# A change to a kernel

A Trainium2 kernel in Tile. Each change is traced through the code before it is run; then its result is given, and at the end why.

## The inputs

From the reference program:

~~~python
D_MODEL = 1024
BATCH = 1
SEQ = 2048
DEPTH = 2
N_MEM = 256
BLOCK_Q = 128
MIX_WIDTH = D_MODEL
MEM_WIDTH = D_MODEL // 4
MAIN_WIDTH = MIX_WIDTH - MEM_WIDTH
MEM_HEADS = 4
MEM_DIM = MEM_WIDTH // MEM_HEADS
MLA_V = 64
MLA_HEADS = MAIN_WIDTH // MLA_V
MLA_NOPE = 64
MLA_ROPE = 32
MLA_QK = MLA_NOPE + MLA_ROPE
Q_LORA = 384
KV_LORA = 256
ROPE_THETA = 10000.0
MAX_POS_OFFSET = 4096
FOX_DIM = 64
FOX_HEADS = MAIN_WIDTH // FOX_DIM
EPS = 1e-6
N_A = (DEPTH + 1) // 2
N_B = DEPTH // 2
A_IN = Q_LORA + KV_LORA + MLA_ROPE + MEM_WIDTH + MIX_WIDTH
B_IN = 3 * MAIN_WIDTH + FOX_HEADS + MEM_WIDTH + MIX_WIDTH
kernel_name = "hybrid_mla_fox_memory_trunk"
_drawn_inputs = setup_inputs
def setup_inputs(seed: int = 0) -> dict:
    key = jax.random.key(seed)
    ks = jax.random.split(key, 16)
    f32 = jnp.float32
    def nrm(k, shape, fan_in):
        return jax.random.normal(k, shape, f32) * (fan_in ** -0.5)
    def gain(k, shape):
        return 1.0 + 0.01 * jax.random.normal(k, shape, f32)
    x = jax.random.normal(ks[0], (BATCH, SEQ, D_MODEL), f32)
    mem = jax.random.normal(ks[1], (BATCH, N_MEM, D_MODEL), f32)
    positions = (jax.random.randint(ks[2], (BATCH, 1), 0, MAX_POS_OFFSET, dtype=jnp.int32)
                 + jnp.arange(SEQ, dtype=jnp.int32)[None, :])
    return {
        "x": x,
        "mem": mem,
        "positions": positions,
        "norm_pre": gain(ks[3], (DEPTH, D_MODEL)),
        "norm_post": gain(ks[4], (DEPTH, D_MODEL)),
        "mem_norm": gain(ks[5], (D_MODEL,)),
        "w_mem_kv": nrm(ks[6], (DEPTH, D_MODEL, 2 * MEM_WIDTH), D_MODEL),
        "w_out": nrm(ks[7], (DEPTH, MIX_WIDTH, D_MODEL), MIX_WIDTH),
        "w_in_a": nrm(ks[8], (N_A, D_MODEL, A_IN), D_MODEL),
        "q_norm_a": gain(ks[9], (N_A, Q_LORA)),
        "kv_norm_a": gain(ks[10], (N_A, KV_LORA)),
        "w_q_up_a": nrm(ks[11], (N_A, Q_LORA, MLA_HEADS * MLA_QK), Q_LORA),
        "w_kv_up_a": nrm(ks[12], (N_A, KV_LORA, MLA_HEADS * (MLA_NOPE + MLA_V)), KV_LORA),
        "w_in_b": nrm(ks[13], (N_B, D_MODEL, B_IN), D_MODEL),
        "b_f": jax.random.uniform(ks[14], (N_B, FOX_HEADS), f32, 1.0, 4.0),
    }
def setup_inputs(seed=0):
    import zlib
    import numpy as np
    out = dict(_drawn_inputs(seed))
    spreads = {}
    factors = {'norm_pre': 3.072,
     'norm_post': 5.169,
     'mem_norm': 6.571,
     'q_norm_a': 7.62,
     'kv_norm_a': 4.515}
    for name, (base, spread) in spreads.items():
        noise = np.random.default_rng([zlib.crc32(name.encode()), seed]).standard_normal(out[name].shape)
        drawn = base * np.exp(spread * noise) if base else spread * noise
        out[name] = __import__('jax').numpy.asarray(drawn.astype(out[name].dtype))
    for name, factor in factors.items():
        out[name] = (out[name] * factor).astype(out[name].dtype)
    return out
~~~

## The kernel

This version passes the check below. Parts that the changes do not touch are left out, as marked.

~~~python
import math
from contextlib import ExitStack
import numpy as np
import concourse.bass as bass
import concourse.bass_isa as bass_isa
import concourse.tile as tile
from concourse import mybir
from concourse._compat import with_exitstack
F32 = mybir.dt.float32
F32R = mybir.dt.float32r
F16 = mybir.dt.float16
BF16 = mybir.dt.bfloat16
I32 = mybir.dt.int32
AF = mybir.ActivationFunctionType
ALU = mybir.AluOpType
AX = mybir.AxisListType
PSUM = bass.MemoryType.PSUM
DRAM = bass.MemoryType.DRAM
P = 128
D = 1024
S = 2048
NT = S // P
KC = D // P
G = 512
NG = S // G
HEADS = 12
DH = 64
NOPE = 64
ROPE = 32
QK = NOPE + ROPE
QL = 384
KVL = 256
NMEM = 256
MEMW = 256
# ... lines 35 to 40 stand in the diff
B_Q, B_K, B_V, B_F, B_QM, B_GATE = 0, 768, 1536, 2304, 2316, 2572
class Trunk:
    def __init__(self, tc, ins, out):
        self.tc, self.nc, self.i, self.out = tc, tc.nc, ins, out
        self.alt = 0
    def hi(self, eng, out, in_, scale=1.0):
        nc = self.nc
        if eng == "act":
            nc.scalar.activation(out, in_, AF.Copy, scale=scale)
        elif eng == "dve":
            if isinstance(scale, float) and scale == 1.0:
                nc.vector.tensor_copy(out, in_)
            else:
                nc.vector.tensor_scalar(out, in_, scale, None, op0=ALU.mult)
        else:
            nc.gpsimd.tensor_scalar(out, in_, scale, 0.0, op0=ALU.mult, op1=ALU.add)
    def lo(self, eng, out, in_, hi, scale=1.0):
        nc = self.nc
        e = nc.vector if eng == "dve" else nc.gpsimd
        if hi.dtype == F32R:
            hi = hi.bitcast(F32)
        if isinstance(scale, float) and scale == 1.0:
            e.tensor_tensor(out=out, in0=in_, in1=hi, op=ALU.subtract)
        else:
            e.scalar_tensor_tensor(out=out, in0=in_, scalar=scale, in1=hi, op0=ALU.mult, op1=ALU.subtract)
    def evac(self, out, in_):
        self.alt ^= 1
        if self.alt:
            self.nc.scalar.activation(out, in_, AF.Copy)
        else:
            self.nc.vector.tensor_copy(out, in_)
    def rstd(self, pool, ssq, n, width, bufs=None):
        nc = self.nc
        v = pool.tile([P, width], F32, name="rs_v", tag="rs_v", bufs=bufs)
        s = pool.tile([P, width], F32, name="rs_s", tag="rs_s", bufs=bufs)
        r = pool.tile([P, width], F32, name="rs_r", tag="rs_r", bufs=bufs)
        t = pool.tile([P, width], F32, name="rs_t", tag="rs_t", bufs=bufs)
        o = pool.tile([P, width], F32, name="rs_o", tag="rs_o", bufs=bufs)
        nc.vector.tensor_scalar(v, ssq, 1.0 / n, EPS, op0=ALU.mult, op1=ALU.add)
        nc.scalar.activation(s, v, AF.Sqrt)
        nc.vector.reciprocal(r, s)
        nc.vector.tensor_tensor(out=t, in0=r, in1=r, op=ALU.mult)
        nc.vector.tensor_tensor(out=t, in0=t, in1=v, op=ALU.mult)
        nc.vector.tensor_scalar(t, t, -0.5, 1.5, op0=ALU.mult, op1=ALU.add)
        nc.vector.tensor_tensor(out=o, in0=r, in1=t, op=ALU.mult)
        return o
    def mm3(self, out, pairs, start=True, stop=True):
        nc = self.nc
        n = len(pairs)
        for i, (a, b) in enumerate(pairs):
            nc.tensor.matmul(out, lhsT=a, rhs=b, start=start and i == 0, stop=stop and i == n - 1)
    def constants(self, ctx):
        tc, nc, i = self.tc, self.nc, self.i
        cp = ctx.enter_context(tc.tile_pool(name="consts", bufs=1))
        self.cp = cp
        idf = cp.tile([P, P], F32, name="idf")
        nc.gpsimd.memset(idf, 0.0)
        nc.gpsimd.affine_select(out=idf, in_=idf, compare_op=ALU.not_equal, fill=1.0, base=0,
                                pattern=[[-1, P]], channel_multiplier=1)
        idr = cp.tile([P, P], F32R, name="idr")
        nc.vector.tensor_copy(idr, idf)
        idb = cp.tile([P, P], BF16, name="idb")
        nc.vector.tensor_copy(idb, idf)
        mqk = cp.tile([P, P], BF16, name="mqk")
        nc.gpsimd.memset(mqk, 0.0)
        nc.gpsimd.affine_select(out=mqk, in_=mqk, compare_op=ALU.is_ge, fill=NEG, base=0,
                                pattern=[[-1, P]], channel_multiplier=1)
        mkq = cp.tile([P, P], BF16, name="mkq")
        nc.gpsimd.memset(mkq, 0.0)
        nc.gpsimd.affine_select(out=mkq, in_=mkq, compare_op=ALU.is_ge, fill=NEG, base=0,
                                pattern=[[1, P]], channel_multiplier=-1)
        ones = cp.tile([P, P], F32, name="ones")
        nc.gpsimd.memset(ones, 1.0)
        self.idf, self.idr, self.idb, self.mqk, self.mkq, self.ones = idf, idr, idb, mqk, mkq, ones
        dp = ctx.enter_context(tc.tile_pool(name="scratch", bufs=1, space=DRAM))
        self.dp = dp
        self.qs = [dp.tile([P, S], F32, name=f"qs{c}") for c in range(6)]
        self.ks = [dp.tile([P, S], F32, name=f"ks{c}") for c in range(6)]
# ... lines 119 to 125 left out
        self.fr = dp.tile([HEADS, 1 + 2 * NG, S], F32R, name="frd")
        self.vs = [dp.tile([S, HEADS * DH], F32, name=f"vs{l}") for l in range(2)]
        self.qms = [[dp.tile([P, S], F32, name=f"qms{l}_{c}") for c in range(2)] for l in range(2)]
        self.gs = [[dp.tile([P, S], F32, name=f"gs{l}_{c}") for c in range(KC)] for l in range(2)]
        self.kms = [[dp.tile([P, NMEM], F32, name=f"kms{l}_{c}") for c in range(2)] for l in range(2)]
# ... lines 131 to 134 left out
    def norm_t(self, pools, src, gain, hi_out, lo_out, sizes=D):
        nc = self.nc
        xp, sp, pp = pools
# ... lines 138 to 145 left out
        for half in range(2):
            pt = pp.tile([P, 4, P], F32, name="npt", tag="npt")
            for j in range(4):
                c = half * 4 + j
                nc.tensor.transpose(pt[:, j, :], xn[:, c * P:(c + 1) * P], self.idf)
            h = hi_out[:, half * 4:half * 4 + 4, :]
            self.hi("act", h, pt)
            self.lo("dve", lo_out[:, half * 4:half * 4 + 4, :], pt, h)
    def mem_kv(self):
        tc, nc, i = self.tc, self.nc, self.i
        with tc.tile_pool(name="mk", bufs=1) as mp, tc.tile_pool(name="mkx", bufs=2) as xp, \
             tc.tile_pool(name="mks", bufs=2) as sp, \
             tc.tile_pool(name="mkp", bufs=2, space=PSUM) as pp, \
             tc.tile_pool(name="mkp2", bufs=2, space=PSUM) as p2:
# ... lines 160 to 166 left out
            for l in range(2):
# ... lines 168 to 171 left out
                for c in range(KC):
                    self.hi("pool", wh[:, c, :], w[:, c, :])
                    self.lo("dve", wl[:, c, :], w[:, c, :], wh[:, c, :])
# ... lines 175 to 192 left out
    def rope_tables(self, tp, pp):
# ... lines 194 to 206 left out
        two_pi = 2.0 * math.pi
        parts, rest = [], two_pi
        for bits in (5, 13, 21):
            c = math.floor(rest * 2.0 ** bits) / 2.0 ** bits
            parts.append(c)
            rest -= c
        parts.append(float(np.float32(rest)))
        magic = 1.5 * 2.0 ** 23
        pi = float(np.nextafter(np.float32(math.pi), np.float32(0.0)))
        for g in range(NG):
# ... lines 217 to 222 left out
            for which, dst in (("cos", self.cos), ("sin", self.sin)):
# ... lines 224 to 232 left out
                if which == "cos":
                    nc.vector.tensor_scalar(r, r, math.pi / 2, None, op0=ALU.add)
# ... lines 235 to 238 left out
                else:
                    nc.scalar.activation(o, r, AF.Sin, scale=col[:, 1:2])
                nc.sync.dma_start(out=dst[:, sl], in_=o)
    def chunk_w(self, wp, wsrc, cols, eng_lo="pool"):
        nc = self.nc
        n = sum(b - a for a, b in cols)
        w = wp.tile([P, KC, P], F32, name="cw", tag="cw")
        off = 0
        for a, b in cols:
            nc.sync.dma_start(out=w[:, :, off:off + b - a], in_=wsrc[:, a:b].rearrange("(c p) n -> p c n", p=P))
            off += b - a
# ... lines 250 to 252 left out
        self.lo(eng_lo, wl[:, :, 0:n], w[:, :, 0:n], wh[:, :, 0:n])
        return wh, wl, n
    def proj_chunk(self, wp, stp, pp, wsrc, cols, hn, sink):
        wh, wl, n = self.chunk_w(wp, wsrc, cols)
        st = stp.tile([P, S], F32, name="pst", tag="pst")
        for g in range(NG):
# ... lines 259 to 271 left out
    def prologue(self, hp, src, l):
        tc, nc, i = self.tc, self.nc, self.i
        hn = []
        for g in range(NG):
            hh = hp.tile([P, KC, G], F32R, name=f"hh{g}")
            hl = hp.tile([P, KC, G], F32R, name=f"hl{g}")
            hn.append((hh, hl))
        with tc.tile_pool(name="prx", bufs=2) as xp, tc.tile_pool(name="prs", bufs=3) as sp, \
             tc.tile_pool(name="prp", bufs=3, space=PSUM) as pp, tc.tile_pool(name="prg", bufs=1) as gp:
# ... lines 281 to 287 left out
    def proj_a(self):
        tc, nc, i = self.tc, self.nc, self.i
        w = i["w_in_a"][0]
        with tc.tile_pool(name="hn", bufs=1) as hp:
            hn = self.prologue(hp, lambda t: i["x"][0, t * P:(t + 1) * P, :], 0)
            with tc.tile_pool(name="pw", bufs=2) as wp, tc.tile_pool(name="pst", bufs=2) as stp, \
                 tc.tile_pool(name="rt", bufs=1) as tp, \
                 tc.tile_pool(name="pp", bufs=6, space=PSUM) as pp:
# ... lines 296 to 318 left out
    def up_a(self):
        tc, nc, i = self.tc, self.nc, self.i
        with tc.tile_pool(name="uw", bufs=1) as up, tc.tile_pool(name="uwr", bufs=2) as rp, \
             tc.tile_pool(name="uc", bufs=2) as cpool, tc.tile_pool(name="us", bufs=2) as sp, \
             tc.tile_pool(name="ust", bufs=3) as stp, \
             tc.tile_pool(name="upp", bufs=5, space=PSUM) as pp, tc.tile_pool(name="ups", bufs=1, space=PSUM) as pss, \
             tc.tile_pool(name="upv", bufs=2, space=PSUM) as pv:
# ... lines 326 to 332 left out
            W = {}
            for nm, n, kc in (("qn", 768, 3), ("qr", 384, 3), ("qs", 384, 3), ("kn", 768, 2), ("kv", 768, 2)):
                W[nm] = [(up.tile([P, n], F32R, name=f"w{nm}h{c}"), up.tile([P, n], F32R, name=f"w{nm}l{c}"))
                         for c in range(kc)]
            hr = ROPE // 2
            for c in range(3):
                w = rp.tile([P, HEADS, QK], F32, name="uwq", tag="uw")
                nc.sync.dma_start(out=w.rearrange("p h d -> p (h d)"), in_=i["w_q_up_a"][0, c * P:(c + 1) * P, :])
                for nm, segs, d in (("qn", ((0, NOPE, 0),), NOPE), ("qr", ((NOPE, ROPE, 0),), ROPE),
                                    ("qs", ((NOPE + hr, hr, 0), (NOPE, hr, hr)), ROPE)):
                    h, lo = (x.rearrange("p (h d) -> p h d", d=d) for x in W[nm][c])
                    for a, n, o in segs:
                        self.hi("act", h[:, :, o:o + n], w[:, :, a:a + n])
                        self.lo("dve" if nm != "qs" else "pool", lo[:, :, o:o + n], w[:, :, a:a + n], h[:, :, o:o + n])
            for c in range(2):
                w = rp.tile([P, HEADS, NOPE + DH], F32, name="uwk", tag="uw")
                nc.sync.dma_start(out=w.rearrange("p h d -> p (h d)"), in_=i["w_kv_up_a"][0, c * P:(c + 1) * P, :])
                for nm, a in (("kn", 0), ("kv", NOPE)):
                    h, lo = (x.rearrange("p (h d) -> p h d", d=DH) for x in W[nm][c])
                    self.hi("pool", h, w[:, :, a:a + DH])
                    self.lo("dve", lo, w[:, :, a:a + DH], h)
            for g in range(NG):
# ... lines 355 to 360 left out
                for c in range(5):
                    self.hi("act", ch[:, c, :], c32[:, c, :], scale=gq[:, c:c + 1])
                    self.lo("dve", cl[:, c, :], c32[:, c, :], ch[:, c, :], scale=gq[:, c:c + 1])
                rs = []
                for nm, lo_c, hi_c, n in (("q", 0, 3, QL), ("k", 3, 5, KVL)):
                    acc = sp.tile([P, G], F32, name="uacc" + nm, tag="uacc" + nm, bufs=1)
                    nc.gpsimd.tensor_tensor(out=acc, in0=c32[:, lo_c, :], in1=c32[:, lo_c, :], op=ALU.mult)
                    for c in range(lo_c + 1, hi_c):
                        t = sp.tile([P, G], F32, name="usq", tag="usq")
                        nc.gpsimd.tensor_tensor(out=t, in0=c32[:, c, :], in1=c32[:, c, :], op=ALU.mult)
                        nc.gpsimd.tensor_tensor(out=acc, in0=acc, in1=t, op=ALU.add)
                    ps = pss.tile([P, G], F32, name="uss", tag="uss")
                    nc.tensor.matmul(ps, lhsT=self.ones, rhs=acc, start=True, stop=True)
                    v = self.rstd(sp, ps, n, G, bufs=1)
                    r = sp.tile([P, G], F32, name="ur" + nm, tag="ur" + nm)
                    nc.gpsimd.tensor_scalar(r, v, 1.0, 0.0, op0=ALU.mult, op1=ALU.add)
                    rs.append(r)
# ... lines 378 to 382 left out
                def up_mm(nm, m, lo_c):
                    ps = pp.tile([P, G], F32, name="upp", tag="upp")
                    prs = []
                    for c in range(len(W[nm])):
                        h, lo = W[nm][c]
                        ms = slice(m * P, (m + 1) * P)
                        prs += [(h[:, ms], ch[:, lo_c + c, :]), (h[:, ms], cl[:, lo_c + c, :]), (lo[:, ms], ch[:, lo_c + c, :])]
# ... lines 390 to 396 left out
                for m in range(3):
                    pr = up_mm("qr", m, 0)
# ... lines 399 to 411 left out
                for t in range(4):
# ... lines 413 to 418 left out
                    for n in range(2):
# ... lines 420 to 422 left out
                        for c in range(2):
                            h, lo = W["kv"][c]
                            prs += [(ch[:, 3 + c, tsl], h[:, ns]), (ch[:, 3 + c, tsl], lo[:, ns]), (cl[:, 3 + c, tsl], h[:, ns])]
                        self.mm3(ps, prs)
                        nc.scalar.activation(st[:, ns], ps, AF.Copy, scale=rt)
                    nc.sync.dma_start(out=self.vs[0][g * G + t * P:g * G + (t + 1) * P, :], in_=st)
    def proj_b(self):
# ... lines 430 to 432 left out
        with tc.tile_pool(name="hn", bufs=1) as hp, tc.tile_pool(name="fl", bufs=1) as fp:
            hn = self.prologue(hp, lambda t: self.h1[t], 1)
            fl = fp.tile([P, NT, HEADS], F32, name="flog")
            with tc.tile_pool(name="vw", bufs=2) as wp, tc.tile_pool(name="vst", bufs=3) as stp, \
                 tc.tile_pool(name="vpp", bufs=6, space=PSUM) as pp:
                for ch in range(3):
# ... lines 439 to 443 left out
                    for c in range(KC):
                        self.hi("pool", wh[:, c], wr[:, c])
                        self.lo("pool" if ch else "dve", wl[:, c], wr[:, c], wh[:, c])
                    for t in range(NT):
                        hh, hl = hn[t // 4]
                        o = slice((t % 4) * P, (t % 4) * P + P)
                        ps = pp.tile([P, VW], F32, name="vps", tag="vps")
                        self.mm3(ps, [pr for c in range(KC) for pr in (
                            (hh[:, c, o], wh[:, c]), (hh[:, c, o], wl[:, c]), (hl[:, c, o], wh[:, c]))])
                        nv = min(VW, HEADS * DH - ch * VW)
                        st = stp.tile([P, VW], F32, name="vst", tag="vst")
                        self.evac(st[:, 0:nv], ps[:, 0:nv])
                        nc.sync.dma_start(out=self.vs[1][t * P:(t + 1) * P, ch * VW:ch * VW + nv], in_=st[:, 0:nv])
                        if nv < VW:
                            nc.vector.tensor_copy(fl[:, t, :], ps[:, nv:VW])
            with tc.tile_pool(name="pw", bufs=2) as wp, tc.tile_pool(name="pst", bufs=2) as stp, \
                 tc.tile_pool(name="ft", bufs=1) as tp, tc.tile_pool(name="pp", bufs=5, space=PSUM) as pp, \
                 tc.tile_pool(name="fpp", bufs=2, space=PSUM) as fpp:
                for c in range(6):
                    self.proj_plain(wp, stp, pp, w, B_K + c * P, self.kbs[c], hn)
                    if c == 0:
                        self.forget(tp, fpp, fl)
                for c in range(6):
                    self.proj_plain(wp, stp, pp, w, B_Q + c * P, self.qbs[c], hn)
                for c in range(2):
                    self.proj_plain(wp, stp, pp, w, B_QM + c * P, self.qms[1][c], hn)
                for c in range(KC):
                    self.proj_gate(wp, stp, pp, w, B_GATE + c * P, self.gs[1][c], hn)
    def forget(self, tp, fpp, fl):
        nc, i = self.nc, self.i
        bf = tp.tile([P, HEADS], F32, name="fbf")
        self.bcast_row(bf, i["b_f"][0])
        nf = NT * HEADS
        z = tp.tile([P, NT, HEADS], F32, name="fz")
        nc.vector.tensor_tensor(out=z, in0=fl, in1=bf[:, None, :].to_broadcast([P, NT, HEADS]), op=ALU.add)
        a = tp.tile([P, NT, HEADS], F32, name="fa")
        nc.vector.tensor_scalar(a, z, -1.0, None, op0=ALU.mult)
        nc.vector.tensor_tensor(out=a, in0=a, in1=z, op=ALU.min)
        e = tp.tile([P, NT, HEADS], F32, name="fe")
        nc.scalar.activation(e, a, AF.Exp)
        nc.scalar.activation(e, e, AF.Ln, bias=1.0)
        nc.vector.tensor_scalar(z, z, 0.0, None, op0=ALU.min)
        lf = tp.tile([P, NT, HEADS], F32, name="flf")
        nc.vector.tensor_tensor(out=lf, in0=z, in1=e, op=ALU.subtract)
        cum = tp.tile([P, NT, HEADS], F32, name="fcum")
        nc.vector.memset(cum[:, 0, :], 0.0)
        for t in range(1, NT):
            nc.vector.tensor_tensor(out=cum[:, t, :], in0=cum[:, t - 1, :], in1=lf[:, t - 1, :], op=ALU.add)
        tri = tp.tile([P, P], F32, name="ftri")
        nc.gpsimd.memset(tri, 1.0)
        nc.gpsimd.affine_select(out=tri, in_=tri, compare_op=ALU.is_ge, fill=0.0, base=0,
                                pattern=[[1, P]], channel_multiplier=-1)
        F = tp.tile([HEADS, S], F32, name="fF")
        for g in range(NG):
            ps = fpp.tile([HEADS, G], F32, name="fps", tag="fps")
            for j in range(4):
                t = g * 4 + j
                o = ps[:, j * P:(j + 1) * P]
                nc.tensor.matmul(o, lhsT=lf[:, t, :], rhs=tri, start=True, stop=False)
                nc.tensor.matmul(o, lhsT=cum[:, t, :], rhs=self.ones, start=False, stop=True)
            nc.vector.tensor_copy(F[:, g * G:(g + 1) * G], ps)
        one = tp.tile([HEADS, G], F32R, name="fone")
        nc.vector.tensor_copy(one, self.ones[0:HEADS, 0:1].to_broadcast([HEADS, G]))
        for b in range(NG):
            sl = slice(b * G, (b + 1) * G)
            nc.gpsimd.dma_start(out=self.fr[:, 0, sl], in_=one)
            for g in range(NG):
                d = tp.tile([HEADS, G], F32, name="fd", tag="fd")
                nc.vector.tensor_scalar(d, F[:, sl], F[:, g * G:g * G + 1], -math.sqrt(DH), op0=ALU.subtract, op1=ALU.mult)
                dh = tp.tile([HEADS, G], F32R, name="fdh", tag="fdh", bufs=2)
                nc.vector.tensor_copy(dh, d)
                dl = tp.tile([HEADS, G], F32R, name="fdl", tag="fdl", bufs=2)
                self.lo("dve", dl, d, dh)
                nc.gpsimd.dma_start(out=self.fr[:, 1 + 2 * g, sl], in_=dh)
                nc.gpsimd.dma_start(out=self.fr[:, 2 + 2 * g, sl], in_=dl)
    def attention(self, l, y):
        tc, nc = self.tc, self.nc
        with ExitStack() as ctx:
            e = ctx.enter_context
            pools = dict(
                kr=e(tc.tile_pool(name="a_kr", bufs=1)), k=e(tc.tile_pool(name="a_k", bufs=2)),
# ... lines 525 to 552 stand in the diff
                for g in range(NG):
                    units.append(("mla" if l == 0 else "fox", h, g, st))
            for h in range(MEMH):
                st = {}
# ... lines 557 to 582 stand in the diff
        self.nk = {"mla": 4 * (g + 1), "fox": 4 * (g + 1), "mem": NMEM // P}[kind]
        self.scale = QK ** -0.5 if kind == "mla" else DH ** -0.5
        self.causal = kind != "mem"
    def load(self):
        K, nc, l, h, g, st = self.K, self.K.nc, self.l, self.h, self.g, self.st
        ap = K.ap
        sl = slice(g * G, (g + 1) * G)
        r = slice((h % 2) * DH, (h % 2) * DH + DH)
        if not st:
            self.load_head()
        if self.kind == "mla":
# ... lines 594 to 601 stand in the diff
            self.nmrow = qh[QK:QK + 1]
            self.passes = [((kh, QK + 1), (qh, QK + 1)), ((kl, QK), (qh, QK)), ((kh, QK), (ql, QK))]
            self.mx_ops = ((qh, QK), (kh, QK))
        else:
            src = K.qbs[h // 2] if self.kind == "fox" else K.qms[l][h // 2]
# ... lines 607 to 622 stand in the diff
            self.nmrow = qb[DH:DH + 1]
            self.passes = [((ka, P), (qa, P)), ((kb, nb), (qb, nb))]
    def load_head(self):
        K, nc, l, h, st = self.K, self.K.nc, self.l, self.h, self.st
        ap = K.ap
        r = slice((h % 2) * DH, (h % 2) * DH + DH)
        n = self.nk_all()
        if self.kind == "mla":
            kr = ap["kr"].tile([QK, S], F32, name="kraw", tag="kraw")
            nc.sync.dma_start(out=kr[0:NOPE], in_=K.ks[h // 2][r, :])
            nc.sync.dma_start(out=kr[NOPE:QK], in_=K.krs)
            kh = ap["k"].tile([QK + 1, S], F32R, name="kh", tag="kh")
            kl = ap["k"].tile([QK, S], F32R, name="kl", tag="kl")
            nc.vector.tensor_copy(kh[QK:QK + 1], K.ones[0:1, 0:1].to_broadcast([1, S]))
            for b in range(NG):
                sl = slice(b * G, (b + 1) * G)
                K.hi("pool", kh[0:QK, sl], kr[:, sl])
                K.lo("pool", kl[:, sl], kr[:, sl], kh[0:QK, sl])
            st["k"] = (kh, kl)
            vsrc = K.vs[l]
        else:
            w = n * P
            src = K.kbs[h // 2] if self.kind == "fox" else K.kms[l][h // 2]
            nb = DH + 1 + (2 * NG if self.kind == "fox" else 0)
            kr = ap["kr"].tile([P, w], F32, name="kraw", tag="kraw")
            nc.sync.dma_start(out=kr[0:DH], in_=src[r, :])
            nc.sync.dma_start(out=kr[DH:P], in_=src[r, :])
            ka = ap["k"].tile([P, w], F32R, name="kh", tag="kh")
            kb = ap["k"].tile([nb, w], F32R, name="kl", tag="kl")
            if self.kind == "fox":
                nc.gpsimd.dma_start(out=kb[DH:nb], in_=K.fr[h])
            else:
                nc.vector.tensor_copy(kb[DH:DH + 1], K.ones[0:1, 0:1].to_broadcast([1, w]))
            for b in range(max(1, w // G)):
                sl = slice(b * G, min((b + 1) * G, w))
                K.hi("pool", ka[:, sl], kr[:, sl])
                K.hi("dve", kb[0:DH, sl], kr[0:DH, sl])
                K.lo("pool", ka[DH:P, sl], kr[DH:P, sl], ka[DH:P, sl])
            st["k"] = (ka, kb)
            vsrc = K.vs[l] if self.kind == "fox" else K.vms[l]
        v = ap["v"].tile([P, n, DH], F32, name="vraw", tag="vraw")
        nc.sync.dma_start(out=v, in_=vsrc[:, h * DH:(h + 1) * DH].rearrange("(t p) d -> p t d", p=P))
        m = ap["s"].tile([P, 1], F32, name="vm", tag="vm")
        nc.vector.tensor_reduce(out=m, in_=v.rearrange("p t d -> p (t d)"), axis=AX.X, op=ALU.max, apply_absolute_value=True)
        ma = ap["s"].tile([P, 1], F32, name="vma", tag="vma")
        nc.gpsimd.partition_all_reduce(ma, m, channels=P, reduce_op=bass_isa.ReduceOp.max)
        nc.vector.tensor_scalar(ma, ma, 1.0e-30, None, op0=ALU.max)
        e = ap["s"].tile([P, 1], F32, name="ve", tag="ve")
        nc.vector.tensor_scalar(e.bitcast(I32), ma.bitcast(I32), 0x7F800000, None, op0=ALU.bitwise_and)
        sc = ap["s"].tile([P, 1], F32, name="vsc", tag="vsc")
        nc.vector.reciprocal(sc, e)
        nc.vector.tensor_scalar(sc, sc, 2.0 ** 14, None, op0=ALU.mult)
        iv = ap["s"].tile([P, 1], F32, name="viv", tag="viv")
        nc.vector.tensor_scalar(iv, e, 2.0 ** -14, None, op0=ALU.mult)
        vh = ap["v"].tile([P, n, DH + 2], F16, name="vh", tag="vh")
        vl = ap["v"].tile([P, n, DH], F16, name="vl", tag="vl")
        nc.gpsimd.memset(vh[:, :, DH:DH + 2], 1.0)
        K.hi("pool", vh[:, :, 0:DH], v, scale=sc)
        K.lo("dve", vl, v, vh[:, :, 0:DH], scale=sc)
        st["v"] = (vh, vl, iv)
    def nk_all(self):
        return NT if self.causal else NMEM // P
# ... lines 685 to 734 stand in the diff
                steps.append([(j, 0, 0, G, False), (j + 1, G, 0, G, False)])
            d = 4 * g
            steps.append([(d, 0, 0, G, True), (d + 1, G, P, G - P, True), (d + 3, 2 * G - P, 3 * P, P, True)])
            steps.append([(d + 2, 0, 2 * P, 2 * P, True)])
        else:
            steps.append([(0, 0, 0, G, False), (1, G, 0, G, False)])
# ... lines 741 to 778 stand in the diff
        vh, vl, _ = self.st["v"]
        if self.pv is None:
            self.pv = K.ap["pv"].tile([P, 4, DH + 1], F32, name="pv", tag="pv")
        for kt, off, q0, w, diag in blocks:
            for t in range(q0 // P, 4):
                o = off + t * P - q0
                for i, (p, v, n) in enumerate(((ph, vh, DH + 1), (ph, vl, DH), (pl, vh, DH + 1))):
                    nc.tensor.matmul(self.pv[:, t, 0:n], lhsT=p[:, o:o + P], rhs=v[:, kt, 0:n],
                                     start=self.first, stop=False, skip_group_check=True)
                    self.first = False
    def finish(self):
        K, nc, g, h = self.K, self.K.nc, self.g, self.h
        ap = K.ap
        iv = self.st["v"][2]
        r = ap["s"].tile([P, 4], F32, name="r4", tag="r4")
        nc.vector.reciprocal(r, self.pv[:, :, DH])
        col = (h if self.causal else HEADS + h) * DH
        nc.vector.scalar_tensor_tensor(out=self.y[:, 4 * g:4 * g + 4, col:col + DH], in0=self.pv[:, :, 0:DH], scalar=iv,
                                       in1=r[:, :, None].to_broadcast([P, 4, DH]), op0=ALU.mult, op1=ALU.mult)
def out_proj(K, l, y, resid, dst):
    tc, nc, i = K.tc, K.nc, K.i
    with tc.tile_pool(name="ow", bufs=1) as wp, tc.tile_pool(name="owr", bufs=2) as rp, \
         tc.tile_pool(name="ox", bufs=2) as xp, tc.tile_pool(name="os", bufs=3) as sp, \
         tc.tile_pool(name="opt", bufs=4, space=PSUM) as pt_, tc.tile_pool(name="opo", bufs=2, space=PSUM) as po:
        gain = wp.tile([P, D], F32, name="ogain")
        K.bcast_row(gain, i["norm_post"][l])
        W = []
        for c in range(KC):
            w = rp.tile([P, D], F32, name="ow", tag="ow")
            nc.sync.dma_start(out=w, in_=i["w_out"][l, c * P:(c + 1) * P, :])
            wh = wp.tile([P, D], F32R, name=f"owh{c}")
            wl = wp.tile([P, D], F32R, name=f"owl{c}")
            K.hi("act" if c % 2 else "dve", wh, w)
            K.lo("pool" if c % 2 else "dve", wl, w, wh)
            W.append((wh, wl))
        for t in range(NT):
            if t % 2 == 0:
                gt = xp.tile([P, KC, 2 * P], F32, name="ogt", tag="ogt")
                for c in range(KC):
                    nc.sync.dma_start(out=gt[:, c, :], in_=K.gs[l][c][:, t * P:(t + 2) * P])
            h = xp.tile([P, D], F32, name="oh", tag="oh")
            nc.sync.dma_start(out=h, in_=resid(t))
            zh = xp.tile([P, KC, P], F32R, name="ozh", tag="ozh")
            zl = xp.tile([P, KC, P], F32R, name="ozl", tag="ozl")
            for half in range(2):
                hs = slice(half * 4, half * 4 + 4)
                pt = pt_.tile([P, 4, P], F32, name="opt", tag="opt")
                for j in range(4):
                    c = half * 4 + j
                    nc.tensor.transpose(pt[:, j, :], y[:, t, c * P:(c + 1) * P], K.idf)
                z = xp.tile([P, 4, P], F32, name="oz", tag="oz")
                nc.vector.tensor_tensor(out=z, in0=pt, in1=gt[:, hs, (t % 2) * P:(t % 2) * P + P], op=ALU.mult)
                K.hi("act", zh[:, hs, :], z)
                K.lo("pool", zl[:, hs, :], z, zh[:, hs, :])
            ps = po.tile([P, D], F32, name="ops", tag="ops")
            for n in range(2):
                ns = slice(n * G, (n + 1) * G)
                K.mm3(ps[:, ns], [pr for c in range(KC) for pr in (
                    (zh[:, c, :], W[c][0][:, ns]), (zh[:, c, :], W[c][1][:, ns]), (zl[:, c, :], W[c][0][:, ns]))])
            sq = xp.tile([P, D], F32, name="osq", tag="osq", bufs=1)
            ssq = sp.tile([P, 1], F32, name="ossq", tag="ossq")
            nc.scalar.activation(sq, ps, AF.Square, accum_out=ssq)
            r = K.rstd(sp, ssq, D, 1)
            o = xp.tile([P, D], F32, name="oo", tag="oo")
            nc.vector.scalar_tensor_tensor(out=o, in0=ps, scalar=r, in1=gain, op0=ALU.mult, op1=ALU.mult)
            nc.vector.tensor_tensor(out=o, in0=o, in1=h, op=ALU.add)
            nc.sync.dma_start(out=dst(t), in_=o)
@with_exitstack
def trunk_kernel(ctx, tc, ins, out):
    K = Trunk(tc, ins, out)
    K.constants(ctx)
    K.mem_kv()
    K.proj_a()
    K.up_a()
    with tc.tile_pool(name="ya", bufs=1) as yp:
        y = yp.tile([P, NT, D], F32, name="ya")
        K.attention(0, y)
        out_proj(K, 0, y, lambda t: ins["x"][0, t * P:(t + 1) * P, :], lambda t: K.h1[t])
    K.proj_b()
    with tc.tile_pool(name="yb", bufs=1) as yp:
# ... lines 859 to 877 left out
~~~

## The check

Each version is built for the chip and then run in the instruction-level simulator with its race detector on. The run must end, and the outputs must be finite and agree with the reference within bounds. A version can fail by a data race, a semaphore race, a deadlock, NaN or inf, wrong values, a read of memory that it has not written, or a refusal by the build. The simulator fills memory that was never written with NaN and refuses most reads of bytes that still belong to an earlier tile. Tile gives a tile its slot at its first write; tiles of one tag take their slots in the order in which the code first writes them, while other ready work may be reordered; a deadlock over slots is found when the kernel is built. The race detector takes semaphore waits and drains, with what follows from them, as order. Queue order serves between TensorE's matmuls and transposes, except in the row-tile case below; on another engine it does not order a compute instruction's write after an earlier compute instruction's read, whatever the distance. It also counts as data races, when nothing orders them, two engines on one PSUM bank and 32-partition quadrant, reads included; two matmuls from different row tiles of one tiling mode into one bank and quadrant; and two Pool instructions in which different Q7 cores both read or both write the same 16 partitions, the cores being counted from each operand's start partition. A wait on an engine's compute instruction covers its earlier compute instructions. Most reads of SBUF or PSUM bytes last written under another tensor's name are refused, padding included.

## Change 1, to the kernel above

~~~diff
--- before.py
+++ after.py
@@ -35,6 +35,8 @@
 MEMH = 4
 EPS = 1e-6
 THETA = 10000.0
+LEAD = 3.0
+LAG = 2
 LOGP = 8.0 * math.log(2.0)
 NEG = -1.0e30
 A_CQ, A_CKV, A_KR, A_QM, A_GATE = 0, 384, 640, 672, 928
@@ -525,28 +527,31 @@
                 q=e(tc.tile_pool(name="a_q", bufs=2)), v=e(tc.tile_pool(name="a_v", bufs=2)),
                 p=e(tc.tile_pool(name="a_p", bufs=3)), s=e(tc.tile_pool(name="a_s", bufs=3)),
                 c=e(tc.tile_pool(name="a_c", bufs=1)),
-                ps=e(tc.tile_pool(name="a_ps", bufs=2, space=PSUM)),
+                ps=e(tc.tile_pool(name="a_ps", bufs=4, space=PSUM)),
                 pm=e(tc.tile_pool(name="a_pm", bufs=2, space=PSUM)),
                 pv=e(tc.tile_pool(name="a_pv", bufs=2, space=PSUM)),
             )
             self.ap = pools
             if l == 1:
                 self.qm_t, self.qb_t = [], []
-                ind = pools["c"].tile([1 + 2 * NG, NG, G], F32, name="ind")
-                nc.gpsimd.memset(ind, 1.0)
+                inds = []
                 for g in range(NG):
+                    ind = pools["q"].tile([1 + 2 * NG, G], F32, name="ind", tag="qh", bufs=5)
+                    nc.gpsimd.memset(ind, 1.0)
                     for lo_b, hi_b in ((-(1 + 2 * g), 0), (0, 2 + 2 * g)):
                         cm = 1 if lo_b else -1
                         base = lo_b if lo_b else hi_b
-                        nc.gpsimd.affine_select(out=ind[:, g, :], in_=ind[:, g, :], compare_op=ALU.is_ge, fill=0.0,
+                        nc.gpsimd.affine_select(out=ind, in_=ind, compare_op=ALU.is_ge, fill=0.0,
                                                 base=base, pattern=[[0, G]], channel_multiplier=cm)
+                    inds.append(ind)
+                for g in range(2 * NG):
+                    qb = pools["c"].tile([DH + 1 + 2 * NG, G], F32R, name=f"qb{g}")
+                    nc.vector.tensor_copy(qb[DH:DH + 1 + 2 * NG, :], inds[g % NG])
+                    self.qb_t.append(qb)
                 for g in range(NG):
                     qm = pools["c"].tile([DH + 1 + 2 * NG, G], F32R, name=f"qm{g}")
-                    qb = pools["c"].tile([DH + 1 + 2 * NG, G], F32R, name=f"qb{g}")
-                    for t in (qm, qb):
-                        nc.vector.tensor_copy(t[DH:DH + 1 + 2 * NG, :], ind[:, g, :])
+                    nc.vector.tensor_copy(qm[DH:DH + 1 + 2 * NG, :], inds[g])
                     self.qm_t.append(qm)
-                    self.qb_t.append(qb)
             units = []
             for h in range(HEADS):
                 st = {}
@@ -557,26 +562,50 @@
                 for g in range(NG):
                     units.append(("mem", h, g, st))
             objs = [Unit(self, l, y, *u) for u in units]
-            n = len(objs)
-            objs[0].load()
-            objs[1].load()
-            for _ in objs[0].max_steps():
-                pass
-            objs[0].nm()
-            for u in range(n):
-                if u + 2 < n:
-                    objs[u + 2].load()
-                nxt = list(objs[u + 1].max_closures()) if u + 1 < n else []
-                steps = objs[u].main_closures()
-                k = 0
-                for si, s in enumerate(steps):
-                    want = math.ceil(len(nxt) * (si + 1) / len(steps))
-                    while k < want:
-                        nxt[k]()
-                        k += 1
-                    s()
-                if u + 1 < n:
-                    objs[u + 1].nm()
+            run_units(objs)
+def run_units(objs):
+    n = len(objs)
+    maxq = []
+    for u, o in enumerate(objs):
+        for f, c in o.max_closures():
+            maxq.append((u, f, c))
+        maxq.append((u, o.nm, 0.0))
+    start, t = [], 0.0
+    need = [0.0] * n
+    for u, f, c in maxq:
+        need[u] += c
+    acc, lead = 0.0, 0.0
+    for u, o in enumerate(objs):
+        start.append(t)
+        acc += need[u]
+        lead = max(lead, acc - t)
+        t += sum(c for _, c in o.main_closures())
+    lead += LEAD
+    loaded = 0
+    k = 0
+    done = 0.0
+    pend = []
+    def advance(target):
+        nonlocal k, done, loaded
+        while k < len(maxq) and done <= target:
+            u, f, c = maxq[k]
+            while loaded < min(n, u + 2):
+                objs[loaded].load()
+                loaded += 1
+            f()
+            done += c
+            k += 1
+    def flush(keep):
+        while len(pend) > keep:
+            pend.pop(0)()
+    t = 0.0
+    for u, o in enumerate(objs):
+        for f, c in o.main_closures():
+            advance(t + lead)
+            f(pend)
+            flush(LAG)
+            t += c
+    flush(0)
 class Unit:
     def __init__(self, K, l, y, kind, h, g, st):
         self.K, self.l, self.y, self.kind, self.h, self.g, self.st = K, l, y, kind, h, g, st
@@ -594,8 +623,8 @@
             q = ap["q"].tile([QK, G], F32, name="qraw", tag="qraw")
             nc.sync.dma_start(out=q[0:NOPE], in_=K.qs[h // 2][r, sl])
             nc.sync.dma_start(out=q[NOPE:QK], in_=K.qrs[h // 4][(h % 4) * ROPE:(h % 4 + 1) * ROPE, sl])
-            qh = ap["q"].tile([QK + 1, G], F32R, name="qh", tag="qh", bufs=3)
-            ql = ap["q"].tile([QK, G], F32R, name="ql", tag="ql", bufs=3)
+            qh = ap["q"].tile([QK + 1, G], F32R, name="qh", tag="qh", bufs=5)
+            ql = ap["q"].tile([QK, G], F32R, name="ql", tag="ql", bufs=5)
             K.hi("pool", qh[0:QK], q)
             K.lo("pool", ql, q, qh[0:QK])
             kh, kl = st["k"]
@@ -607,16 +636,19 @@
             q = ap["q"].tile([P, G], F32, name="qraw", tag="qraw")
             nc.sync.dma_start(out=q[0:DH], in_=src[r, sl])
             nc.sync.dma_start(out=q[DH:P], in_=src[r, sl])
-            qa = ap["q"].tile([P, G], F32R, name="qh", tag="qh", bufs=3)
+            qa = ap["q"].tile([P, G], F32R, name="qh", tag="qh", bufs=5)
             K.hi("pool", qa, q)
             ka, kb = st["k"]
             if self.kind == "fox":
-                qb, qm = K.qb_t[g], K.qm_t[g]
+                qb, qm = K.qb_t[g + NG * (h % 2)], K.qm_t[g]
                 K.hi("pool", qm[0:DH], q[0:DH])
                 nb = DH + 1 + 2 * NG
                 self.mx_ops = ((qm, nb), (kb, nb))
             else:
-                qb = ap["q"].tile([DH + 1, G], F32R, name="ql", tag="ql", bufs=3)
+                if l == 1:
+                    qb = K.qb_t[g + NG * (h % 2)]
+                else:
+                    qb = ap["q"].tile([DH + 1, G], F32R, name="ql", tag="ql", bufs=5)
                 nb = DH + 1
                 self.mx_ops = ((qa, DH), (kb, DH))
             K.lo("pool", qb[0:DH], q[0:DH], qa[0:DH])
@@ -685,50 +717,42 @@
     def max_closures(self):
         K, nc, g = self.K, self.K.nc, self.g
         ap = K.ap
-        (q, qr), (k, kr) = self.mx_ops
-        self.mx = ap["s"].tile([P, 4, 2], F32, name="mx", tag="mx")
-        nchunk = (self.nk * P + 2 * G - 1) // (2 * G)
-        self.nchunk = nchunk
         out = []
         for t in range(4):
             nk = (4 * g + t + 1 if self.causal else self.nk) * P
-            def f(t=t, nk=nk):
-                for c in range((nk + 2 * G - 1) // (2 * G)):
-                    w = min(2 * G, nk - c * 2 * G)
-                    ps = ap["pm"].tile([P, 2 * G], F32, name="pm", tag="pm", bufs=1)
-                    for a in range(0, w, G):
-                        b = min(a + G, w)
-                        k0 = c * 2 * G + a
-                        diag = self.causal and k0 + b - a == nk
-                        nc.tensor.matmul(ps[:, a:b], lhsT=q[0:qr, t * P:(t + 1) * P], rhs=k[0:kr, k0:k0 + b - a],
-                                         start=True, stop=not diag)
-                        if diag:
-                            nc.tensor.matmul(ps[:, b - P:b], lhsT=K.idb, rhs=K.mqk, start=False, stop=True)
+            for c in range((nk + G - 1) // G):
+                def f(t=t, nk=nk, c=c):
+                    (q, qr), (k, kr) = self.mx_ops
+                    if t == 0 and c == 0:
+                        self.mx = ap["s"].tile([P, 4, NG], F32, name="mx", tag="mx", bufs=4)
+                        if self.causal and g:
+                            nc.gpsimd.memset(self.mx, -3.0e38)
+                    w = min(G, nk - c * G)
+                    diag = self.causal and c * G + w == nk
+                    ps = ap["pm"].tile([P, G], F32, name="pm", tag="pm")
+                    nc.tensor.matmul(ps[:, 0:w], lhsT=q[0:qr, t * P:(t + 1) * P], rhs=k[0:kr, c * G:c * G + w],
+                                     start=True, stop=not diag)
+                    if diag:
+                        nc.tensor.matmul(ps[:, w - P:w], lhsT=K.idb, rhs=K.mqk, start=False, stop=True)
                     nc.vector.tensor_reduce(out=self.mx[:, t, c:c + 1], in_=ps[:, 0:w], axis=AX.X, op=ALU.max)
-                if nchunk == 2 and nk <= 2 * G:
-                    nc.vector.tensor_copy(self.mx[:, t, 1:2], self.mx[:, t, 0:1])
-            out.append(f)
+                out.append((f, 0.065 + 0.00104 * min(G, nk - c * G)))
+        self.nchunk = g + 1 if self.causal else 1
         return out
-    def max_steps(self):
-        for f in self.max_closures():
-            yield f()
     def nm(self):
         K, nc = self.K, self.K.nc
         ap = K.ap
         nm = ap["s"].tile([P, 4], F32R, name="nm", tag="nm")
         m = self.mx[:, :, 0]
-        if self.nchunk == 2:
-            m2 = ap["s"].tile([P, 4], F32, name="mx2", tag="mx2")
-            nc.vector.tensor_tensor(out=m2, in0=m, in1=self.mx[:, :, 1], op=ALU.max)
-            m = m2
+        if self.nchunk > 1:
+            m = ap["s"].tile([P, 4], F32, name="mx2", tag="mx2")
+            nc.vector.tensor_reduce(out=m, in_=self.mx[:, :, 0:self.nchunk], axis=AX.X, op=ALU.max)
         nc.vector.tensor_scalar(nm, m, -1.0, LOGP / self.scale, op0=ALU.mult, op1=ALU.add)
-        ps = ap["pm"].tile([1, G], F32, name="pn", tag="pm", bufs=1)
+        ps = ap["pm"].tile([1, G], F32, name="pn", tag="pm")
         for t in range(4):
             nc.tensor.matmul(ps[:, t * P:(t + 1) * P], lhsT=nm[:, t:t + 1], rhs=K.idr, start=True, stop=True)
         nc.scalar.activation(self.nmrow, ps, AF.Copy)
     def main_closures(self):
         g = self.g
-        tiles = []
         steps = []
         if self.causal:
             for j in range(0, 4 * g, 2):
@@ -741,38 +765,40 @@
         self.pv = None
         self.first = True
         out = []
-        pend = []
-        def flush(keep):
-            while len(pend) > keep:
-                self.pv_step(*pend.pop(0))
-        for s in steps:
-            def f(s=s):
-                pend.append(self.s_step(s))
-                flush(1)
-            out.append(f)
-        def fin():
-            flush(0)
-            self.finish()
-        out.append(fin)
+        for j, s in enumerate(steps):
+            def f(pend, s=s, last=j == len(steps) - 1):
+                r = self.s_step(s)
+                def after():
+                    self.pv_step(*r)
+                    if last:
+                        self.finish()
+                pend.append(after)
+            out.append((f, 0.065 + 0.00104 * sum(b[3] for b in s)))
         return out
     def s_step(self, blocks):
         K, nc = self.K, self.K.nc
         ap = K.ap
-        ps = ap["ps"].tile([P, 2 * G], F32, name="ps", tag="ps")
-        for kt, off, q0, w, diag in blocks:
-            n = len(self.passes)
-            for i, ((k, kr), (q, qr)) in enumerate(self.passes):
-                nc.tensor.matmul(ps[:, off:off + w], lhsT=k[0:kr, kt * P:(kt + 1) * P], rhs=q[0:qr, q0:q0 + w],
-                                 start=i == 0, stop=i == n - 1 and not diag)
-            if diag:
-                nc.tensor.matmul(ps[:, off:off + P], lhsT=K.idb, rhs=K.mkq, start=False, stop=True)
+        pf = ap["p"].tile([P, 2 * G], F32, name="pf", tag="pf")
+        ph = ap["p"].tile([P, 2 * G], F16, name="ph", tag="ph", bufs=4)
+        pl = ap["p"].tile([P, 2 * G], F16, name="pl", tag="pl", bufs=4)
         w = max(b[1] + b[3] for b in blocks)
-        pf = ap["p"].tile([P, 2 * G], F32, name="pf", tag="pf")
-        nc.scalar.activation(pf[:, 0:w], ps[:, 0:w], AF.Exp, scale=self.scale)
-        ph = ap["p"].tile([P, 2 * G], F16, name="ph", tag="ph")
-        pl = ap["p"].tile([P, 2 * G], F16, name="pl", tag="pl")
+        for half in range(0, w, G):
+            ps = ap["ps"].tile([P, G], F32, name="ps", tag="ps")
+            for kt, off, q0, bw, diag in blocks:
+                if not half <= off < half + G:
+                    continue
+                o = off - half
+                n = len(self.passes)
+                for i, ((k, kr), (q, qr)) in enumerate(self.passes):
+                    nc.tensor.matmul(ps[:, o:o + bw], lhsT=k[0:kr, kt * P:(kt + 1) * P], rhs=q[0:qr, q0:q0 + bw],
+                                     start=i == 0, stop=i == n - 1 and not diag)
+                if diag:
+                    nc.tensor.matmul(ps[:, o:o + P], lhsT=K.idb, rhs=K.mkq, start=False, stop=True)
+            hw = min(G, w - half)
+            nc.scalar.activation(pf[:, half:half + hw], ps[:, 0:hw], AF.Exp, scale=self.scale)
         K.hi("act", ph[:, 0:w], pf[:, 0:w])
-        K.lo("dve", pl[:, 0:w], pf[:, 0:w], ph[:, 0:w])
+        K.cnt = getattr(K, "cnt", 0) + 1
+        K.lo("pool" if K.cnt % 4 == 0 else "dve", pl[:, 0:w], pf[:, 0:w], ph[:, 0:w])
         return blocks, ph, pl
     def pv_step(self, blocks, ph, pl):
         K, nc, g = self.K, self.K.nc, self.g
~~~

### Trace

1. The hunks, in the diff's order.
 - Constants `LEAD = 3.0` and `LAG = 2`.
 - Pools: `a_ps` goes to 4 bufs. Layer 1's `ind` becomes four `[9, G]` tiles on tag "qh" (bufs 5). There are eight fixed `qb` tiles and four fixed `qm` tiles.
 - `run_units` replaces the unit loop and runs the max pass ahead of the main pass by `lead`.
 - `load`: tags qh and ql get 5 bufs. `qb` is `K.qb_t[g + NG * (h % 2)]` for fox, and in layer 1 for mem too.
 - `max_closures` and `nm`: one `[P, G]` PSUM tile per chunk, `mx` is `[P, 4, NG]` with bufs 4, and a reduce runs over the chunks.
 - `main_closures` and `s_step`: closures take a shared `pend`, `ps` is one bank per half, ph and pl get 4 bufs, and every fourth `lo` goes to Pool.

2. PSUM. `ps` is 2 KiB × 4 = 4 banks, `pm` takes 2, and `pv` (4·65·4 = 1040 B, padded to a bank) takes 2. The total is 8 of 8, which fits.

3. SBUF, layer 1, per partition: y 65536, kraw 8192, kh and kl 32768, qraw 4096, qh 10240, v tags 16512, p tags 12288 + 8192 + 8192 = 28672, c tiles 12 × 2048 = 24576, small tiles about 1024, printed constants 2304. The sum is about 193900 against about 208 KiB. Layer 0 replaces the c tiles with ql at 10240 and is smaller. Space closes.

4. Indicator rows. For g = 0 the first select keeps p ≥ 1 and the second keeps p ≤ 2, so rows 1 and 2 hold 1. Row 0 is 0, as `qm` needs. `inds[g % NG]` matches index `g + NG * (h % 2)` for both parities. All nine rows are written by `memset` before the selects, under the same tile. Closed.

5. Is `mx` read where unwritten? For causal g > 0 the Pool `memset` fills all of it, and chunks 0..g are then written. For g = 0 and mem, only column 0 is read, and each t writes it. In g = 1, t = 0, nk = 640 gives c = 0 and 1, so w is 512 and 128. Closed.

6. `s_step` halves. The diagonal step has offsets 0 (512), 512 (384) and 896 (128). Half 0 takes the first and half 512 takes the others at o = 0 and 384, which fill 512 columns. The step `(d+2, 0, 2P, 2P)` has w = 256 and hw = 256. The Exp reads only columns that matmuls wrote. The Pool `lo` has SBUF operands only, so PSUM does not bar it there. Closed.

7. Costs. Max of unit g is 1.5912 + 2.38992g: 1.591, 3.981, 6.371, 8.761, or 20.704 per head. Main of unit g has 2g + 1 steps of 1.12996 and one of 0.33124: 1.461, 3.721, 5.981, 8.241, or 19.404 per head. A mem unit costs 4 × 0.33124 = 1.325 for max and 1.130 for main.

8. Lead. `lead = max(lead, acc - t)`. At head h, g = 3 this is 20.704(h+1) − 19.404h − 11.163 = 9.541 + 1.3h, which at h = 11 is 23.84. The mem units reach at most about 19.85. So lead = 23.84 + 3.0 = 26.84. Since lead ≥ acc[u] − start[u], every `nm` is emitted before its unit's first `s_step`. No main step precedes its own row.

9. First trip. `advance(26.84)` runs max for units 0 to 5 (sum 26.276) and the first closure of unit 6. `while loaded < min(n, u + 2)` has then loaded units 0..7 before main of unit 0. Is that a deadlock, with only five qh slots? The qh of unit 5 waits for main(0). Main(0) needs `nm(0)`, the ps, pf, ph, pl and pv tags, and k and v of head 0. None of those waits on load(5), so main(0) is ready work and may be scheduled around it. Each chain load(x) → main(x−5) → max(x−5) → load(x−5) steps to a lower unit. In layer 0 nothing closes a cycle.

10. Layer 1 has fixed `qb_t` tiles, so code order decides whose data a reader gets. Eight tiles serve units at distance 8. Does load(u+8) come after the last `s_step` of u? Load(u+8) is emitted when the max queue reaches unit u+7. For u = 0: last target 27.97, against unit 7 beginning at 32.65. For u = 3: last main step at t = 19.07, target 45.91, against unit 10 beginning at 46.98. Both hold, the second narrowly. Later heads lose 1.3 of lead each, so fox against fox holds.

11. Fox to mem. Unit 47 (h = 11, g = 3) starts at t = 11 × 19.404 + 11.163 = 224.61. The target is 251.45, and the fox max work ends at 248.45. The excess over mem work is 3.0 at step 0 and 3.0 + 1.13·s at step s.

12. Mem unit j is unit 48 + j, and its max begins at 1.325·j. At s = 5 the excess is 8.65, above 6 × 1.325 = 7.95, so unit 54's max has begun and `objs[55].load()` has been emitted. Unit 55 is mem h = 1, g = 3, so its `qb` is `K.qb_t[3 + 4]` = qb_t[7]. Unit 47 is fox h = 11, g = 3: also qb_t[7]. Unit 47 has 8 steps, so steps 5, 6 and 7 still read qb_t[7] after load(55) in code order.

13. What those reads wait on. They now depend on `K.lo("pool", qb[0:DH], q[0:DH], qa[0:DH])` of unit 55. That reads `qa`, tag "qh", bufs 5, the fifth qh after unit 50's. Its slot frees only when all accessors of unit 50's `qa` are done. Those include `s_step` of unit 50 through `((ka, P), (qa, P))`.

14. Can `s_step` of unit 50 go before step 5 of unit 47? Its `ps` tile shares tag "ps" with unit 47's, and tiles of one tag are first written in code order. Unit 47's step-5 `ps` comes first, and its second pass reads `qb`. The circle is: step 5 of unit 47 → `lo` of load(55) → qh slot of unit 50 → `s_step` of unit 50 → `ps` of step 5 of unit 47. Nothing on it can be reordered, because each link is a data dependence or a tag's order.

15. Were slots plentiful, the same overlap would give unit 47 mem residuals in place of fox ones, hence wrong values. The slot circle stands in the way, and no instruction runs before the build meets it. By the last step of unit 47 the excess is 10.91, so load(56) and load(57) are also emitted before main of units 48 and 49, the users of qb_t[0] and qb_t[1]. The fault is not confined to one unit.

16. Remaining place: `pend` holds at most 2 entries after each flush, and ph and pl have 4 slots. `self.pv` is set on each unit's own object, and two pv slots cover a unit handover. This closes.

17. Ranking. The certain fault is the circle over the qh slots, through the fixed tile qb_t[7], in layer 1's passage from fox to mem. It would be found when the kernel is built. Wrong values from the same overlap would come only behind it. The forecast is a deadlock.

Verdict before the run: it deadlocks (chance of passing: 4 in 100).

### Result

The version deadlocked.

~~~text
DeadlockException: Deadlock detected!
Tile kl_35051 (needed by I-35052, InstTensorCopy from kernel.py::687) is waiting for a slot of tag 'kl' (without tag= or offset=, a tile's tag is its name) of pool 'a_k' (bufs=2); all of that tag's slots are held by kl_33413, kl_34393.
Tile kraw_35354 (needed by I-35355, InstDMACopy from kernel.py::680) is waiting for a slot of tag 'kraw' (without tag= or offset=, a tile's tag is its name) of pool 'a_kr' (bufs=1); all of that tag's slots are held by kraw_35047.
Tile kh_35050 (needed by I-35053, InstTensorScalarPtr from kernel.py::58) is waiting for a slot of tag 'kh' (without tag= or offset=, a tile's tag is its name) of pool 'a_k' (bufs=2); all of that tag's slots are held by kh_33412, kh_34392.
Tile vh_35070 (needed by I-35072, InstMemset from kernel.py::711) is waiting for a slot of tag 'vh' (without tag= or offset=, a tile's tag is its name) of pool 'a_v' (bufs=2); all of that tag's slots are held by vh_33441, vh_34412.
Tile vraw_35675 (needed by I-35676, InstDMACopy from kernel.py::696) is waiting for a slot of tag 'vraw' (without tag= or offset=, a tile's tag is its name) of pool 'a_v' (bufs=2); all of that tag's slots are held by vraw_35056, vraw_35363.
Tile viv_35375 (needed by I-35376, InstTensorScalarPtr from kernel.py::708) is waiting for a slot of tag 'viv' (without tag= or offset=, a tile's tag is its name) of pool 'a_s' (bufs=3); all of that tag's slots are held by viv_33439, viv_34410, viv_35068.
Tile qh_35078 (needed by I-35079, InstTensorScalarPtr from kernel.py::58) is waiting for a slot of tag 'qh' (without tag= or offset=, a tile's tag is its name) of pool 'a_q' (bufs=5); all of that tag's slots are held by qh_34142, qh_34420, qh_34819, qh_34883, qh_34952.
Tile qraw_35226 (needed by I-35227, InstDMACopy from kernel.py::637) is waiting for a slot of tag 'qraw' (without tag= or offset=, a tile's tag is its name) of pool 'a_q' (bufs=2); all of that tag's slots are held by qraw_35075, qraw_35162.
[cut]
~~~

## Trying a fix

Steps 12 to 14 found it. By the gaps between numbers, qh_34142 is likely unit 47's and qh_35078 unit 52's, queued ahead of unit 55's qh; unit 55 rewrites qb_t[7], which unit 47 still reads. Mem units need rotating qb tiles, since step 15's units 56 and 57 overlap likewise.

~~~diff
--- before.py
+++ after.py
@@ -646,8 +646,5 @@
                 self.mx_ops = ((qm, nb), (kb, nb))
             else:
-                if l == 1:
-                    qb = K.qb_t[g + NG * (h % 2)]
-                else:
-                    qb = ap["q"].tile([DH + 1, G], F32R, name="ql", tag="ql", bufs=5)
+                qb = ap["q"].tile([DH + 1, G], F32R, name="ql", tag="ql", bufs=5)
                 nb = DH + 1
                 self.mx_ops = ((qa, DH), (kb, DH))
~~~

Mem loads no longer touch a fixed tile, so every wait of a load leads to a lower unit, as in layer 0. The eight fixed tiles serve fox only, where the closest margin is 45.91 against 46.98. Tag ql adds 10240 bytes in layer 1: about 204160 of about 212,800. Constants in left-out lines could eat into that room, and the deadlock may have hidden a race or a wrong value; both look unlikely. Chance of passing: 86 in 100.

The patched version passed the check.

The run confirms that with mem `qb` back on tag "ql" the build finds no deadlock and the outputs agree; it was not run on a chip. The patch cures the fault, and adds no order beyond the slots of "ql". It gives up mem's sharing of `K.qb_t`, for 10240 bytes more in layer 1. The total of 204160 was not measured. Fox still rests on `LEAD` and the cost numbers, with a margin of 1.07; a cap in `advance`, counted in units ahead of the main pass, would secure it.

## Why change 1 failed

The rule, from how Tile draws its dependences: a fixed tile has one buffer, so it must not be rewritten in code order before the last reader of its old value. `advance` is limited by `done <= target` alone, which bounds cost and not units, and cheap mem units stretch the same cost over more of them. Before the change, loads ran two units ahead, fox reused a `qb` tile at distance four, and mem took a rotating "ql" tile of its own.

On a chip. The build stops while the instructions are being ordered, so no program exists and nothing reaches a chip.

The trace in hindsight. The forecast was right. Step 12 decided it, with steps 13 and 14 closing the circle. The circle in steps 13 and 14 holds once the slots of "ps" are counted: step 5's tiles can take their first pass, which reads only `qa`, but steps 5 and 6 of unit 47 then hold all four slots, and step 7 and unit 50 wait behind them. The dump points to a shorter one: load(52) waits for the slot of unit 47 itself, and unit 55's qh comes behind it. The patched run settles step 9's doubt: its loads run as far ahead, in both layers, and the build found no deadlock. Step 15's wrong values, given more slots, were not run. The patched version still emits those loads early, load(56) and load(57) included, but they no longer write a tile that an earlier unit has yet to read.

To carry over. When a change lets loads run ahead by a cost budget while fixed tiles are reused at a set unit distance, compute the largest lead in units, also where costly units give way to cheap ones, and compare it with that distance and with the slots of the rotating tags.
